# A change to a kernel

A Trainium2 kernel in Tile for eight cores. Each change is traced through the code before it is run; then its result is given, and at the end why.

## The inputs

From the reference program:

~~~python
D_MODEL = 1024
BATCH = 1
SEQ = 256
DEPTH = 2
CHUNK = 64
D_MIX = D_MODEL
D_LRU = D_MIX // 2
LRU_BLOCKS = 8
LRU_BLOCK = D_LRU // LRU_BLOCKS
CONV_WIDTH = 4
LRU_C = 8.0
D_ATTN = D_MIX - D_LRU
HEAD_DIM = 64
N_Q_HEADS = D_ATTN // HEAD_DIM
N_KV_HEADS = 2
Q_PER_KV = N_Q_HEADS // N_KV_HEADS
D_KV = N_KV_HEADS * HEAD_DIM
WINDOW = 128
WINDOW_CHUNKS = WINDOW // CHUNK
BAND = WINDOW_CHUNKS * CHUNK
ROT_DIM = HEAD_DIM // 4
ROPE_THETA = 500000.0
MASK_VALUE = -1e30
OFF_GATE = D_LRU
OFF_Q = 2 * D_LRU
OFF_K = OFF_Q + D_ATTN
OFF_V = OFF_K + D_KV
D_IN = OFF_V + D_KV
D_FF = 2816
N_EXPERTS = 8
TOP_K = 2
D_FF_EXPERT = 2816
MOE_BLOCK = 256
N_DENSE = (DEPTH + 1) // 2
N_MOE = DEPTH // 2
DEEPNORM_ALPHA = (2 * DEPTH) ** 0.25
DEEPNORM_BETA = (8 * DEPTH) ** -0.25
LN_EPS = 1e-5
kernel_name = 'hybrid_rglru_swa_moe_deepnorm'
F32 = jnp.float32
~~~

The reference program's inputs, by name, type and shape, before any split over the cores:

~~~text
x: bfloat16 [1, 256, 1024]
ln1_g: bfloat16 [2, 1024]
ln1_b: bfloat16 [2, 1024]
w_in: bfloat16 [2, 1024, 1792]
conv_w: bfloat16 [2, 4, 512]
conv_b: bfloat16 [2, 512]
lru_wa: bfloat16 [2, 8, 64, 64]
lru_ba: bfloat16 [2, 512]
lru_wx: bfloat16 [2, 8, 64, 64]
lru_bx: bfloat16 [2, 512]
lru_lambda: bfloat16 [2, 512]
attn_sink: bfloat16 [2, 8]
w_out: bfloat16 [2, 1024, 1024]
ln2_g: bfloat16 [2, 1024]
ln2_b: bfloat16 [2, 1024]
ffn_w_gate: bfloat16 [1, 1024, 2816]
ffn_w_up: bfloat16 [1, 1024, 2816]
ffn_w_down: bfloat16 [1, 2816, 1024]
router_w: bfloat16 [1, 1024, 8]
router_b: bfloat16 [1, 8]
exp_w_gate: bfloat16 [1, 8, 1024, 2816]
exp_w_up: bfloat16 [1, 8, 1024, 2816]
exp_w_down: bfloat16 [1, 8, 2816, 1024]
~~~

## The kernel

This version passes the check below.

~~~python
import numpy as np
import ml_dtypes
from concourse import mybir
import concourse.bass as bass
BF = mybir.dt.bfloat16
F32 = mybir.dt.float32
I32 = mybir.dt.int32
ACT = mybir.ActivationFunctionType
ALU = mybir.AluOpType
AX = mybir.AxisListType
RG = [list(range(8))]
ALPHA = 4.0 ** 0.25
EPS = 1e-5
SYNC = mybir.DependencyInfo(mybir.DependencyClass.Sync, mybir.DependencyReason.DATA)
C8 = ("core_a", "core_b", "hbm")
def input_shard_spec():
    return {
        "conv_w": (None, None, C8),
        "conv_b": (None, C8),
        "lru_wa": (None, C8, None, None),
        "lru_ba": (None, C8),
        "lru_wx": (None, C8, None, None),
        "lru_bx": (None, C8),
        "lru_lambda": (None, C8),
        "attn_sink": (None, C8),
        "ffn_w_gate": (None, None, C8),
        "ffn_w_up": (None, None, C8),
        "ffn_w_down": (None, C8, None),
        "exp_w_gate": (None, C8, None, None),
        "exp_w_up": (None, C8, None, None),
        "exp_w_down": (None, C8, None, None),
    }
def _tables():
    fb = np.zeros((128, 704), np.float32)
    fb[:, 0:128] = np.eye(128)
    k = np.arange(128)
    fb[:, 128:256] = (k[:, None] <= k[None, :]).astype(np.float32)
    fb[:, 256:384] = 1.0
    fb[:, 384:640] = np.arange(1, 257)[None, :]
    P = np.zeros((64, 64), np.float32)
    for i in range(8):
        P[i + 8, i] = 1.0
        P[i, i + 8] = 1.0
    fb[64:128, 640:704] = P
    ff = np.zeros((64, 512), np.float32)
    pos = np.arange(256, dtype=np.float32)
    inv = (np.float32(500000.0) ** (-np.arange(0, 16, 2, dtype=np.float32) / np.float32(16))).astype(np.float32)
    ang = (pos[:, None] * inv[None, :]).astype(np.float32)
    c, s = np.cos(ang).T, np.sin(ang).T
    ff[:, 0:256] = 1.0
    ff[0:8, 0:256] = c
    ff[8:16, 0:256] = c
    ff[0:8, 256:512] = -s
    ff[8:16, 256:512] = s
    return fb.astype(ml_dtypes.bfloat16), ff.astype(ml_dtypes.bfloat16)
def kernel(tc, ins, outs):
    with tc.manual_schedule():
        _body(tc, ins, outs)
def _body(tc, ins, outs):
    nc = tc.nc
    V, S, G, T, SP = nc.vector, nc.scalar, nc.gpsimd, nc.tensor, nc.sync
    tb_np, tf_np = _tables()
    tb_d = nc.inline_tensor(tb_np, name="tab_bf")
    tf_d = nc.inline_tensor(tf_np, name="tab_f")
    with tc.sbuf_pool(name="sb", bufs=1) as sb, tc.sbuf_pool(name="tmp", bufs=1) as tmp, \
            tc.psum_pool(name="ps", bufs=8) as pp:
        def bank(dt=F32, name="ps"):
            return pp.tile([128, 512 if dt == F32 else 1024], dt, name=name, tag="ps")
        xtok = sb.tile([128, 2, 1024], BF, name="xtok", tag="xtok")
        tb = sb.tile([128, 704], BF, name="tb")
        cs = sb.tile([128, 512], BF, name="cs")
        ident, U, ones, iota = tb[:, 0:128], tb[:, 128:256], tb[:, 256:384], tb[:, 384:640]
        Pm = tb[64:128, 640:704]
        cosT, sinT = cs[64:128, 0:256], cs[64:128, 256:512]
        onesD = sb.tile([128, 128], BF, name="onesD")
        nonesD = sb.tile([128, 128], BF, name="nonesD")
        dg = sb.tile([64, 8, 64], BF, name="dg")
        aI = sb.tile([128, 128], F32, name="aI")
        dm = sb.tile([128, 256], BF, name="dm")
        dume = sb.tile([1, 2], F32, name="dume")
        win = [sb.tile([128, 8, 320], BF, name="win0", tag="win0"), None]
        wouts = [sb.tile([128, 8, 1024], BF, name="wout0", tag="wout"), None]
        fgu = sb.tile([128, 2, 8, 352], BF, name="fgu", tag="fgu")
        fg, fu = fgu[:, 0], fgu[:, 1]
        fd = sb.tile([128, 3, 1024], BF, name="fd", tag="fd")
        egs, eus, eds = [], [], []
        prm = sb.tile([64, 128], BF, name="prm")
        prmA = sb.tile([10, 64], BF, name="prmA")
        prmB = sb.tile([6, 64], BF, name="prmB")
        wax = sb.tile([64, 4, 64], BF, name="wax")
        snk = sb.tile([1, 2], BF, name="snk")
        rwb = sb.tile([128, 8, 8], BF, name="rwb")
        rbb = sb.tile([1, 8], BF, name="rbb")
        xv = ins["x"][0].rearrange("(t p) f -> p t f", p=128)
        SP.dma_start(out=xtok[:, 0, :], in_=xv[:, 0, :])
        S.dma_start(out=tb[:, 0:128], in_=tb_d[:, 0:128])
        SP.dma_start(out=xtok[:, 1, :], in_=xv[:, 1, :])
        for i, nme in enumerate(("lru_lambda", "lru_ba", "lru_bx")):
            G.dma_start(out=prmB[2 * i:2 * i + 2, :], in_=ins[nme][:, :])
        V.memset(dm[:], 0.0)
        V.memset(dume[:], 1.0)
        pid = nc.partition_id()
        kvh = pid // 4
        win_off = ((0, pid * 64), (1, pid * 64 + 1024), (2, pid * 64 + 512), (3, kvh * 64 + 1536), (4, kvh * 64 + 1664))
        def load_win(l, j):
            w3 = ins["w_in"][l].rearrange("(k p) c -> p k c", p=128)
            jj, off = win_off[j]
            return SP.dma_start(out=win[l][:, :, 64 * jj:64 * jj + 64], in_=w3[:, :, bass.ds(off, 64)])
        for j in range(5):
            load_win(0, j)
        S.activation(dume[:, 1:2], dume[:, 0:1], ACT.Softplus)
        S.dma_start(out=prmA[0:8, :], in_=ins["conv_w"].rearrange("l k p -> (l k) p"))
        S.dma_start(out=prmA[8:10, :], in_=ins["conv_b"][:, :])
        S.dma_start(out=tb[:, 128:704], in_=tb_d[:, 128:704])
        S.dma_start(out=cs[64:128, :], in_=tf_d[:])
        G.dma_start(out=wax[:, 0:2, :], in_=ins["lru_wa"][:, 0].rearrange("l p c -> p l c"))
        G.dma_start(out=wax[:, 2:4, :], in_=ins["lru_wx"][:, 0].rearrange("l p c -> p l c"))
        G.dma_start(out=snk[:], in_=ins["attn_sink"].rearrange("l o -> o l"))
        later = []
        def q(f):
            later.append(f)
        for i, nme in enumerate(("ln1_g", "ln1_b", "ln2_g", "ln2_b")):
            SP.dma_start(out=prm[16 * i:16 * i + 16, :], in_=ins[nme].rearrange("l (k p) -> (l k) p", p=128))
        wv0 = ins["w_out"][0].rearrange("(h r p) c -> h p r c", h=2, p=64)
        for half in range(2):
            SP.dma_start(out=wouts[0][64 * half:64 * half + 64, :, :], in_=wv0[half])
        SP.dma_start(out=rwb[:], in_=ins["router_w"][0].rearrange("(k p) e -> p k e", p=128))
        SP.dma_start(out=rbb[:], in_=ins["router_b"][:, :])
        q(lambda: SP.dma_start(out=fg, in_=ins["ffn_w_gate"][0].rearrange("(k p) c -> p k c", p=128)))
        q(lambda: SP.dma_start(out=fu, in_=ins["ffn_w_up"][0].rearrange("(k p) c -> p k c", p=128)))
        fdv = ins["ffn_w_down"][0]
        q(lambda: SP.dma_start(out=fd[:, 0:2, :], in_=fdv[0:256, :].rearrange("(m p) c -> p m c", p=128)))
        q(lambda: SP.dma_start(out=fd[0:96, 2, :], in_=fdv[256:352, :]))
        win[1] = sb.tile([128, 8, 320], BF, name="win1", tag="win1")
        for j in range(5):
            q(lambda j=j: load_win(1, j))
        def alloc_wout1():
            wouts[1] = sb.tile([128, 8, 1024], BF, name="wout1", tag="wout")
        wv1 = ins["w_out"][1].rearrange("(h r p) c -> h p r c", h=2, p=64)
        for half in range(2):
            for rr in range(2):
                q(lambda half=half, rr=rr: SP.dma_start(out=wouts[1][64 * half:64 * half + 64, 4 * rr:4 * rr + 4, :],
                                                        in_=wv1[half][:, 4 * rr:4 * rr + 4, :]))
        egv = ins["exp_w_gate"][0, 0].rearrange("(k p) c -> p k c", p=128)
        euv = ins["exp_w_up"][0, 0].rearrange("(k p) c -> p k c", p=128)
        edv = ins["exp_w_down"][0, 0].rearrange("(m p) c -> p m c", p=128)
        def load_e(lst, src, c, tag):
            t = sb.tile([128, 8, 256], BF, name=tag, tag=tag)
            lst.append(t)
            return SP.dma_start(out=t[:], in_=src[:, :, 256 * c:256 * c + 256])
        def load_d(c):
            if c == 7:
                eds.append(sb.tile([128, 8, 1024], BF, name="ed_b", tag="wout"))
            elif c == 0:
                eds.append(sb.tile([128, 14, 1024], BF, name="ed_a"))
            t, o = (eds[0], 2 * c) if c < 7 else (eds[1], 2 * c - 14)
            return SP.dma_start(out=t[:, o:o + 2, :], in_=edv[:, 2 * c:2 * c + 2, :])
        for c in range(11):
            q(lambda c=c: load_e(egs, egv, c, f"eg{c}" if c < 9 else ("fd" if c == 9 else "win0")))
            q(lambda c=c: load_e(eus, euv, c, f"eu{c}" if c < 10 else "win1"))
            q(lambda c=c: load_d(c))
        flight = []
        def batch(n, after):
            for _ in range(min(n, len(later))):
                d = later.pop(0)()
                tc.add_manual_dep(d.ins, after.ins.name, SYNC, reason="load window")
                if len(flight) >= 3:
                    tc.add_manual_dep(d.ins, flight[-3].ins.name, SYNC, reason="queue depth")
                flight.append(d)
        def warm(n):
            b = bank()
            for _ in range(n):
                T.matmul(b[:, 0:256], lhsT=dm[:, 0:128], rhs=dm[:], start=True, stop=True)
        def table(func):
            S.activation(dume[:, 1:2], dume[:, 0:1], func)
        warm(13)
        G.memset(onesD[:], 1.0 / 1024.0)
        G.memset(nonesD[:], -1.0 / 1024.0)
        xT0 = sb.tile([128, 8, 8, 32], BF, name="xT0", tag="xT0")
        def x_half(t):
            ba, bb = bank(BF), bank(BF)
            for dt in range(8):
                p_ = ba if dt < 4 else bb
                T.transpose(p_[:, (dt % 4) * 128:(dt % 4) * 128 + 128], xtok[:, t, dt * 128:dt * 128 + 128], ident)
            for eng, p_, k in ((V, ba, 0), (S, bb, 4)):
                src = p_[:, 0:512].rearrange("p (k r n) -> p r k n", k=4, r=4)
                dst = xT0[:, 4 * t:4 * t + 4, k:k + 4, :]
                if eng is V:
                    V.tensor_copy(dst, src)
                else:
                    S.copy(dst, src)
        x_half(0)
        pt = bank(BF)
        T.transpose(pt[0:64, 16:22], prmB[:], ident[0:6, 0:6])
        T.transpose(pt[0:64, 0:10], prmA[:], ident[0:10, 0:10])
        x_half(1)
        cp = sb.tile([64, 16], F32, name="cp")
        V.tensor_copy(cp[:, 10:16], pt[0:64, 16:22])
        V.tensor_copy(cp[:, 0:10], pt[0:64, 0:10])
        sp_ = sb.tile([64, 2], F32, name="sp")
        S.activation(sp_[:], cp[:, 10:12], ACT.Softplus, scale=-1.0)
        table(ACT.Exp)
        np4 = sb.tile([64, 2], F32, name="np4")
        pp4 = sb.tile([64, 2], F32, name="pp4")
        V.tensor_scalar(out=np4[:], in0=sp_[:], scalar1=-4.0, scalar2=None, op0=ALU.mult)
        V.tensor_scalar(out=pp4[:], in0=sp_[:], scalar1=4.0, scalar2=None, op0=ALU.mult)
        hb = sb.tile([64, 4], F32, name="hb")
        V.tensor_scalar(out=hb[:], in0=cp[:, 12:16], scalar1=0.5, scalar2=None, op0=ALU.mult)
        for i in range(8):
            V.tensor_scalar(out=dg[:, i, :], in0=ident[0:64, 0:64], scalar1=cp[:, i:i + 1], scalar2=None, op0=ALU.mult)
        sk8 = sb.tile([1, 2], BF, name="sk8")
        G.tensor_copy(sk8[:], snk[:])
        ones1 = sb.tile([1, 128], BF, name="ones1")
        G.memset(ones1[:], 1.0)
        mrow = sb.tile([1, 128], BF, name="mrow")
        mcol = sb.tile([1, 128], BF, name="mcol")
        G.memset(mrow[:], 0.0)
        G.memset(mrow[:, 0:64], 1.0)
        G.memset(mcol[:], 0.0)
        G.memset(mcol[:, 64:128], -1e30)
        prmT = sb.tile([128, 64], F32, name="prmT")
        xo = sb.tile([128, 8, 32], F32, name="xo0", tag="xfa")
        def late_params():
            V.tensor_scalar(out=aI[:], in0=ident, scalar1=ALPHA, scalar2=None, op0=ALU.mult)
            V.tensor_copy(xo[:], xT0[:, bass.ds(pid, 1), :, :].squeeze(1))
            pt = bank(BF)
            T.transpose(pt[:, 0:64], prm[:], ident[0:64, 0:64])
            V.tensor_copy(prmT[:], pt[:, 0:64])
        def lnp(which, l):
            i = which * 16 + l * 8
            return prmT[:, i:i + 8].unsqueeze(2).to_broadcast([128, 8, 32])
        def k4(ap):
            return ap[:, 0:128].rearrange("p (k n) -> p k n", k=4)
        def residual(xo):
            zs_ = [bank(), bank()]
            for i in range(2):
                T.matmul(zs_[i][:, 0:128], lhsT=aI[:], rhs=xo[:, 4 * i:4 * i + 4, :], start=True, stop=False, skip_group_check=True)
            return zs_
        def layernorm(zp, which, l, out_f, out_b, nwarm, nxt):
            zb = tmp.tile([128, 8, 32], BF, name="zb")
            zq = tmp.tile([128, 8, 32], BF, name="zq")
            zc = tmp.tile([128, 8, 32], F32, name="zc")
            zs = tmp.tile([128, 8, 32], F32, name="zs")
            for i in range(2):
                V.tensor_copy(zb[:, 4 * i:4 * i + 4, :], k4(zp[i]))
                V.tensor_tensor(out=zq[:, 4 * i:4 * i + 4, :], in0=zb[:, 4 * i:4 * i + 4, :], in1=zb[:, 4 * i:4 * i + 4, :], op=ALU.mult)
            st = bank()
            for j, t in enumerate((zb, zq)):
                for k in range(8):
                    T.matmul(st[:, 32 * j:32 * j + 32], lhsT=onesD[:], rhs=t[:, k, :], start=(k == 0), stop=(k == 7))
            for i in range(2):
                for k in range(8):
                    T.matmul(zp[i][:, 0:128], lhsT=nonesD[:], rhs=zb[:, k:k + 1, :].to_broadcast([128, 4, 32]),
                             start=False, stop=(k == 7), skip_group_check=True)
            if nwarm:
                warm(nwarm)
            m2 = tmp.tile([128, 32], F32, name="m2")
            var = tmp.tile([128, 32], F32, name="var")
            V.tensor_copy(m2[:], st[:, 0:32])
            V.tensor_tensor(out=m2[:], in0=m2[:], in1=m2[:], op=ALU.mult)
            V.tensor_tensor(out=var[:], in0=st[:, 32:64], in1=m2[:], op=ALU.subtract)
            V.tensor_scalar(out=var[:], in0=var[:], scalar1=0.0, scalar2=EPS, op0=ALU.max, op1=ALU.add)
            sd = tmp.tile([128, 32], F32, name="sd")
            V.reciprocal(var[:], var[:])
            S.activation(sd[:], var[:], ACT.Sqrt)
            if nxt is not None:
                table(nxt)
            for i in range(2):
                V.tensor_tensor(out=zc[:, 4 * i:4 * i + 4, :], in0=k4(zp[i]), in1=lnp(which, l)[:, 4 * i:4 * i + 4, :], op=ALU.mult)
            for i in range(2):
                V.tensor_tensor(out=zs[:, 4 * i:4 * i + 4, :], in0=zc[:, 4 * i:4 * i + 4, :],
                                in1=sd[:].unsqueeze(1).to_broadcast([128, 4, 32]), op=ALU.mult)
            for i in range(2):
                last = V.tensor_tensor(out=out_b[:, 4 * i:4 * i + 4, :], in0=zs[:, 4 * i:4 * i + 4, :],
                                       in1=lnp(which + 1, l)[:, 4 * i:4 * i + 4, :], op=ALU.add)
            if out_f is not None:
                V.tensor_tensor(out=out_f[:], in0=zs[:], in1=lnp(which + 1, l), op=ALU.add)
            return last
        ring = {}
        def open_cc(bufs, sems):
            ring["cm"] = tc.collective(replica_groups=RG, shared_outs=bufs, sems=sems)
            ring["cc"] = ring["cm"].__enter__()
            ring["sems"] = list(ring["cc"].sems)
        def close_cc():
            ring["cm"].__exit__(None, None, None)
        def exchange2(outs_, ins_, mode, pattern, **kw):
            cc = ring["cc"]
            sems = [ring["sems"].pop(0) for _ in outs_]
            kw[mode] = pattern
            incs = [cc.remote_dma_broadcast_einops(o, i, remote_sem=r, **kw) for o, i, r in zip(outs_, ins_, sems)]
            for o, r, inc in zip(outs_, sems, incs):
                cc.wait_inc(r, inc, acquire=[o])
        def allgather(xT, xb):
            exchange2([xT[:, :, 4 * i:4 * i + 4, :] for i in range(2)], [xb[:, 4 * i:4 * i + 4, :] for i in range(2)],
                      "repeat", "R p k n -> S p R k n")
        gu = []
        def mixer(l, xT, xo, yr, n1, n2):
            w = win[l]
            A, B, Vp = bank(), bank(), bank()
            for i in range(2):
                for dst, o in ((A, 0), (B, 128)):
                    for dt in range(4 * i, 4 * i + 4):
                        mm = T.matmul(dst[:, 0:256], lhsT=w[:, dt, o:o + 128], rhs=xT[:, :, dt, :], start=(dt == 0), stop=(dt == 7))
            batch(n1, mm)
            def vproj(lo, hi):
                for dt in range(lo, hi):
                    T.matmul(Vp[0:64, 0:256], lhsT=w[:, dt, 256:320], rhs=xT[:, :, dt, :], start=(dt == 0), stop=(dt == 7))
            qk = sb.tile([128, 2, 256], BF, name=f"qk{l}", tag="qk")
            gt = sb.tile([64, 256], F32, name=f"gt{l}", tag="gt")
            vs = sb.tile([64, 256], BF, name=f"vs{l}", tag="vs")
            uc = sb.tile([64, 256], BF, name=f"uc{l}", tag="cv")
            ub = sb.tile([64, 256], BF, name=f"ub{l}", tag="ub")
            S.copy(uc[:], A[0:64, 0:256])
            S.activation(qk[64:128, 0, :], A[64:128, 0:256], ACT.Copy, scale=0.125)
            S.copy(qk[64:128, 1, :], B[64:128, 0:256])
            S.copy(gt[:], B[0:64, 0:256])
            cvp = bank()
            for i, k in enumerate((3, 2, 1, 0)):
                T.matmul(cvp[0:64, i:256], lhsT=dg[:, 4 * l + k, :], rhs=uc[:, 0:256 - i], start=(i == 0), stop=(i == 3), skip_group_check=True)
            V.tensor_scalar(out=ub[:], in0=cvp[0:64, 0:256], scalar1=cp[:, 8 + l:9 + l], scalar2=None, op0=ALU.add)
            Rp = bank()
            T.matmul(Rp[64:128, 0:512], lhsT=Pm, rhs=qk[64:128, :, :], start=True, stop=True)
            vproj(0, 2)
            sc = bank()
            for t in range(2):
                T.matmul(sc[:, 256 * t + 128:256 * t + 129], lhsT=ones1[:], rhs=sk8[:, l:l + 1], start=(t == 0), stop=False, skip_group_check=True)
            T.matmul(sc[:, 0:128], lhsT=mrow[:], rhs=mcol[:], start=False, stop=False, skip_group_check=True)
            gp = bank()
            T.matmul(gp[0:64, 0:256], lhsT=wax[:, l, :], rhs=ub[:], start=True, stop=True)
            T.matmul(gp[0:64, 256:512], lhsT=wax[:, 2 + l, :], rhs=ub[:], start=True, stop=True)
            vproj(2, 8)
            la = sb.tile([64, 256], F32, name=f"la{l}", tag="la")
            vtp = bank(BF)
            t1 = sb.tile([128, 2, 256], BF, name=f"rt1{l}", tag="rt1")
            t2 = sb.tile([128, 2, 256], BF, name=f"rt2{l}", tag="rt2")
            qr = sb.tile([128, 2, 256], BF, name=f"qr{l}", tag="qr")
            cb = cosT.unsqueeze(1).to_broadcast([64, 2, 256])
            sbc = sinT.unsqueeze(1).to_broadcast([64, 2, 256])
            V.tensor_tensor(out=t1[64:128], in0=qk[64:128], in1=cb, op=ALU.mult)
            V.tensor_tensor(out=t2[64:128], in0=Rp[64:128, 0:512].rearrange("p (a b) -> p a b", a=2), in1=sbc, op=ALU.mult)
            V.tensor_tensor(out=qr[64:128], in0=t1[64:128], in1=t2[64:128], op=ALU.add)
            g2 = sb.tile([64, 256], F32, name=f"g2{l}", tag="g2")
            G.tensor_tensor(out=g2[:], in0=gt[:], in1=gt[:], op=ALU.mult)
            G.tensor_scalar(out=g2[:], in0=g2[:], scalar1=0.7978845608028654 * 0.044715, scalar2=0.7978845608028654,
                            op0=ALU.mult, op1=ALU.add)
            G.tensor_tensor(out=g2[:], in0=g2[:], in1=gt[:], op=ALU.mult)
            tr = sb.tile([64, 256], F32, name=f"tr{l}", tag="tr")
            ti = sb.tile([64, 256], F32, name=f"ti{l}", tag="ti")
            av = sb.tile([64, 256], F32, name=f"av{l}", tag="av")
            th = sb.tile([64, 256], F32, name=f"th{l}", tag="th")
            vt = sb.tile([128, 3, 64], BF, name=f"vt{l}", tag="vt")
            S.activation(tr[:], gp[0:64, 0:256], ACT.Tanh, scale=0.5, bias=hb[:, l:l + 1])
            V.tensor_scalar(out=la[:], in0=tr[:], scalar1=1.0, scalar2=np4[:, l:l + 1], op0=ALU.add, op1=ALU.mult)
            S.activation(ti[:], gp[0:64, 256:512], ACT.Tanh, scale=0.5, bias=hb[:, 2 + l:3 + l])
            S.copy(vs[:], Vp[0:64, 0:256])
            S.activation(av[:], la[:], ACT.Exp)
            S.activation(th[:], la[:], ACT.Tanh, scale=-1.0)
            T.matmul(sc[:, 0:128], lhsT=qr[64:128, 0, 0:128], rhs=qr[64:128, 1, 0:128], start=False, stop=True, skip_group_check=True)
            T.matmul(sc[0:64, 256:384], lhsT=qr[64:128, 0, 128:192], rhs=qr[64:128, 1, 64:192], start=False, stop=True, skip_group_check=True)
            T.matmul(sc[64:128, 256:384], lhsT=qr[64:128, 0, 192:256], rhs=qr[64:128, 1, 128:256], start=False, stop=True, skip_group_check=True)
            for i, t0 in enumerate((0, 64, 128)):
                T.transpose(vtp[:, 64 * i:64 * i + 64], vs[:, t0:t0 + 128], ident[0:64, 0:64])
            scv = sc[:, 0:512].rearrange("p (a b) -> p a b", a=2)[:, :, 0:129]
            nm = tmp.tile([128, 2], F32, name="nm")
            a2 = sb.tile([64, 256], F32, name=f"a2{l}", tag="a2")
            V.tensor_reduce(out=nm[:], in_=scv, axis=AX.X, op=ALU.max, negate=True)
            V.tensor_copy(vt[:], vtp[:, 0:192].rearrange("p (a b) -> p a b", a=3))
            V.tensor_tensor(out=a2[:], in0=av[:], in1=av[:], op=ALU.mult)
            V.scalar_tensor_tensor(out=a2[:], in0=a2[:], scalar=1.0, in1=th[:], op0=ALU.add, op1=ALU.mult)
            S.activation(g2[:], g2[:], ACT.Tanh)
            pe = tmp.tile([128, 2, 129], BF, name="pe")
            sm = tmp.tile([128, 2], F32, name="sm")
            for t in range(2):
                S.activation(pe[:, t, :], scv[:, t, :], ACT.Exp, scale=1.0, bias=nm[:, t:t + 1], accum_out=sm[:, t:t + 1])
            S.activation(a2[:], a2[:], ACT.Sqrt, scale=0.25)
            G.tensor_scalar(out=g2[:], in0=g2[:], scalar1=0.5, scalar2=0.5, op0=ALU.mult, op1=ALU.add)
            G.tensor_tensor(out=g2[:], in0=g2[:], in1=gt[:], op=ALU.mult)
            V.scalar_tensor_tensor(out=ti[:], in0=ti[:], scalar=1.0, in1=ub[:], op0=ALU.add, op1=ALU.mult)
            V.reciprocal(sm[:], sm[:])
            pm = sb.tile([128, 2, 128], BF, name=f"pm{l}", tag="pm")
            for t in range(2):
                V.tensor_scalar(out=pm[:, t, :], in0=pe[:, t, 0:128], scalar1=sm[:, t:t + 1], scalar2=None, op0=ALU.mult)
            ptp = bank(BF)
            for t in range(2):
                T.transpose(ptp[:, 128 * t:128 * t + 128], pm[:, t, :], ident)
            pT = tmp.tile([128, 256], BF, name="pT")
            V.tensor_copy(pT[:], ptp[:, 0:256])
            yT = sb.tile([128, 256], BF, name=f"yT{l}")
            op = bank()
            T.matmul(op[64:128, 0:128], lhsT=vt[:, 0, :], rhs=pT[:, 0:128], start=True, stop=True)
            T.matmul(op[64:128, 128:192], lhsT=vt[:, 1, :], rhs=pT[:, 128:192], start=True, stop=True)
            T.matmul(op[64:128, 192:256], lhsT=vt[:, 2, :], rhs=pT[:, 192:256], start=True, stop=True)
            if l == 0:
                late_params()
            zp = residual(xo)
            V.tensor_tensor(out=ti[:], in0=ti[:], in1=a2[:], op=ALU.mult)
            h = sb.tile([64, 256], F32, name=f"h{l}", tag="h")
            V.tensor_tensor_scan(out=h[:], data0=av[:], data1=ti[:], initial=0.0, op0=ALU.mult, op1=ALU.add)
            S.copy(yT[64:128, :], op[64:128, 0:256])
            last = V.tensor_tensor(out=yT[0:64, :], in0=h[:], in1=g2[:], op=ALU.mult)
            exchange2([yr[:]], [yT[:].rearrange("p (s n) -> p s n", s=8)], "rearrange", "R p S n -> S p R n")
            batch(n2, last)
            if l == 1:
                for i in range(4):
                    gu.append(bank(name=f"gu{i}"))
                    V.memset(gu[i][:, 256:512], 0.0)
            for dt in range(8):
                for r in range(8):
                    T.matmul(zp[dt // 4][:, 32 * (dt % 4):32 * (dt % 4) + 32], lhsT=wouts[l][:, r, 128 * dt:128 * dt + 128], rhs=yr[:, r, :],
                             start=False, stop=(r == 7), skip_group_check=True)
            return zp
        def reduce_scatter(part, rc, xo, nwarm):
            table(ACT.Sqrt)
            zp = residual(xo)
            warm(nwarm)
            exchange2([rc[:, :, 4 * i:4 * i + 4, :] for i in range(2)], [part[:, :, 4 * i:4 * i + 4, :] for i in range(2)],
                      "rearrange", "R p S k n -> S p R k n")
            for i in range(2):
                for r in range(8):
                    T.matmul(zp[i][:, 0:128], lhsT=ident, rhs=rc[:, r, 4 * i:4 * i + 4, :], start=False, stop=(r == 7), skip_group_check=True)
            return zp
        yr0 = sb.tile([128, 8, 32], BF, name="yr0")
        yr1 = sb.tile([128, 8, 32], BF, name="yr1")
        x1T = sb.tile([128, 8, 8, 32], BF, name="x1T", tag="x1T")
        rcf = sb.tile([128, 8, 8, 32], BF, name="rcf", tag="rc")
        x2T = sb.tile([128, 8, 8, 32], BF, name="x2T", tag="x2T")
        open_cc([yr0[:], x1T[:], rcf[:], x2T[:]], 7)
        zp = mixer(0, xT0, xo, yr0, 1, 4)
        alloc_wout1()
        x1f = sb.tile([128, 8, 32], F32, name="x1f", tag="xfb")
        x1b = sb.tile([128, 8, 32], BF, name="x1b")
        last = layernorm(zp, 0, 0, x1f, x1b, 20, ACT.Silu)
        allgather(x1T, x1b)
        batch(9, last)
        hT = sb.tile([128, 3, 256], BF, name="hT")
        gbs = [bank() for _ in range(3)]
        def gate_up0(m, lo, hi):
            M = 128 if m < 2 else 96
            for dst, wt in ((0, fg), (256, fu)):
                for dt in range(lo, hi):
                    T.matmul(gbs[m][0:M, dst:dst + 256], lhsT=wt[:, dt, 128 * m:128 * m + M], rhs=x1T[:, :, dt, :],
                             start=(dt == 0 and dst == 0), stop=(dt == 7), skip_group_check=True)
        for m in range(3):
            gate_up0(m, 0, 4)
        for m in range(3):
            M = 128 if m < 2 else 96
            gate_up0(m, 4, 8)
            sg = tmp.tile([128, 256], F32, name="sg")
            S.activation(sg[0:M], gbs[m][0:M, 0:256], ACT.Silu)
            V.tensor_tensor(out=hT[0:M, m, :], in0=sg[0:M], in1=gbs[m][0:M, 256:512], op=ALU.mult)
        part0 = sb.tile([128, 8, 8, 32], BF, name="part0", tag="xtok")
        obs = [bank() for _ in range(4)]
        for m in range(3):
            M = 128 if m < 2 else 96
            for dt in range(8):
                T.matmul(obs[dt // 2][:, 256 * (dt % 2):256 * (dt % 2) + 256], lhsT=fd[0:M, m, 128 * dt:128 * dt + 128], rhs=hT[0:M, m, :],
                         start=(m == 0 and dt % 2 == 0), stop=(m == 2), skip_group_check=True)
        for j in range(4):
            ov = obs[j][:].rearrange("p (k s n) -> p s k n", k=2, s=8)
            if j % 2 == 0:
                S.copy(part0[:, :, 2 * j:2 * j + 2, :], ov)
            else:
                last = V.tensor_copy(part0[:, :, 2 * j:2 * j + 2, :], ov)
        zp = reduce_scatter(part0, rcf, x1f, 14)
        batch(4, last)
        x2f = sb.tile([128, 8, 32], F32, name="x2f", tag="xfa")
        x2b = sb.tile([128, 8, 32], BF, name="x2b")
        last = layernorm(zp, 2, 0, x2f, x2b, 20, ACT.Exp)
        allgather(x2T, x2b)
        close_cc()
        batch(7, last)
        x3t = sb.tile([128, 2, 1024], BF, name="x3t", tag="x1T")
        gall = sb.tile([128, 2, 8], F32, name="gall")
        open_cc([yr1[:], x3t[:], gall[:]], 6)
        zp = mixer(1, x2T, x2f, yr1, 0, 4)
        x3f = sb.tile([128, 8, 32], F32, name="x3f", tag="xfb")
        x3b = sb.tile([128, 8, 32], BF, name="x3b")
        layernorm(zp, 0, 1, x3f, x3b, 0, ACT.Silu)
        x3l = sb.tile([128, 8, 32], BF, name="x3l")
        V.tensor_tensor(out=x3l[:], in0=x3f[:], in1=x3b[:], op=ALU.subtract)
        def token_major(src, name):
            o = sb.tile([128, 256], BF, name=name)
            for i in range(2):
                xtp = bank(BF)
                for dt in range(4 * i, 4 * i + 4):
                    j, h = dt // 2, dt % 2
                    T.transpose(xtp[32 * j:32 * j + 32, 128 * h:128 * h + 128], src[:, dt, :], ident)
                S.copy(o[64 * i:64 * i + 64], xtp[64 * i:64 * i + 64, 0:256])
            return o
        x3o = token_major(x3b, "x3o")
        exchange2([x3t[:, :, 256 * j:256 * j + 256] for j in range(4)], [x3o[32 * j:32 * j + 32, :] for j in range(4)],
                  "repeat", "R (a p) f -> S (R p) a f", sizes={"a": 2})
        lg = bank()
        T.matmul(lg[0:32, 0:8], lhsT=ones1[:, 0:32], rhs=rbb[:], start=True, stop=False)
        for i, t in enumerate((x3b, x3l)):
            for dt in range(8):
                T.matmul(lg[0:32, 0:8], lhsT=t[:, dt, :], rhs=rwb[:, dt, :], start=False, stop=(i == 1 and dt == 7))
        m8 = tmp.tile([32, 8], F32, name="m8")
        V.max(out=m8[:], in_=lg[0:32, 0:8])
        nh = tmp.tile([32, 1], F32, name="nh")
        V.tensor_scalar(out=nh[:], in0=m8[:, 0:1], scalar1=m8[:, 1:2], scalar2=-0.5, op0=ALU.add, op1=ALU.mult)
        msk = tmp.tile([32, 8], F32, name="msk")
        V.tensor_scalar(out=msk[:], in0=lg[0:32, 0:8], scalar1=m8[:, 1:2], scalar2=None, op0=ALU.is_ge)
        gth = tmp.tile([32, 8], F32, name="gth")
        S.activation(gth[:], lg[0:32, 0:8], ACT.Tanh, bias=nh[:], scale=1.0)
        gw = sb.tile([32, 8], F32, name="gw")
        last3 = V.scalar_tensor_tensor(out=gw[:], in0=gth[:], scalar=1.0, in1=msk[:], op0=ALU.add, op1=ALU.mult)
        exchange2([gall[:]], [gw[:]], "repeat", "R (a p) f -> S (R p) a f", sizes={"a": 2})
        close_cc()
        batch(99, last3)
        eh = sb.tile([128, 22, 256], BF, name="eh", tag="fgu")
        ssb = [sb.tile([128, 256], F32, name=f"ssb{i}", tag=("av", "th", "a2", "h")[i]) for i in range(4)]
        for i in range(4):
            G.memset(ssb[i][:], 0.0)
        yTt = sb.tile([128, 8, 256], BF, name="yTt", tag="xtok")
        G.memset(yTt[:], 0.0)
        gs = tmp.tile([128, 2], F32, name="gs")
        mk = tmp.tile([128, 2], BF, name="mk")
        V.tensor_scalar(out=mk[:], in0=gall[:, :, bass.ds(pid, 1)].squeeze(2), scalar1=0.0, scalar2=None, op0=ALU.is_gt)
        V.tensor_copy(gs[:], gall[:, :, bass.ds(pid, 1)].squeeze(2))
        cb_ = bank()
        T.matmul(cb_[:, 0:2], lhsT=U, rhs=mk[:], start=True, stop=False)
        T.matmul(cb_[:, 1:2], lhsT=ones, rhs=mk[:, 0:1], start=False, stop=True)
        T.matmul(cb_[0:1, 8:9], lhsT=ones[:, 0:1], rhs=mk[:, 0:1], start=True, stop=False)
        T.matmul(cb_[0:1, 8:9], lhsT=ones[:, 0:1], rhs=mk[:, 1:2], start=False, stop=True)
        cnt = tmp.tile([1, 1], I32, name="cnt")
        V.tensor_scalar(out=cnt[:], in0=cb_[0:1, 8:9], scalar1=1.0, scalar2=None, op0=ALU.max)
        pmk = tmp.tile([128, 2], F32, name="pmk")
        V.tensor_tensor(out=pmk[:], in0=cb_[:, 0:2], in1=mk[:], op=ALU.mult)
        Gm = sb.tile([128, 2, 256], BF, name="Gm", tag="g2")
        for a in range(2):
            V.tensor_scalar(out=Gm[:, a, :], in0=iota, scalar1=pmk[:, a:a + 1], scalar2=None, op0=ALU.is_equal)
        shp = {}
        for e in (T, S, V):
            n = e.value_load(cnt[0:1, 0:1], min_val=1, max_val=256)
            r0, r1_ = e.shape_register(0), e.shape_register(1)
            e.move_shape([r0], [[(1, n), (1, 1), (1, 1), (1, 1)]])
            if e is not T:
                e.move_shape([r1_], [[(1, n), (256, 2), (1, 1), (1, 1)]])
            shp[e] = (r0, r1_)
        def d1(e, ap):
            return ap.shape_from_register(shp[e][0])
        def d2(e, ap):
            return ap.shape_from_register(shp[e][1])
        xg = sb.tile([128, 8, 256], BF, name="xg", tag="xT0")
        for j in range(4):
            for i in range(2):
                dt = 2 * j + i
                for a in range(2):
                    T.matmul(d1(T, gu[j][:, 256 * i:256 * i + 256]), lhsT=x3t[:, a, 128 * dt:128 * dt + 128], rhs=d1(T, Gm[:, a, :]),
                             start=(a == 0), stop=(a == 1))
            gv = gu[j][:].rearrange("p (k n) -> p k n", k=2)
            e = V if j % 2 else S
            f = V.tensor_copy if j % 2 else S.copy
            if j % 2:
                V.tensor_copy(d2(V, xg[:, 2 * j:2 * j + 2, :]), d2(V, gv))
            else:
                S.activation(d2(S, xg[:, 2 * j:2 * j + 2, :]), d2(S, gv), ACT.Copy)
        SW = sb.tile([128, 2, 256], BF, name="SW", tag="cv")
        for a in range(2):
            V.tensor_scalar(out=SW[:, a, :], in0=iota, scalar1=pmk[:, a:a + 1], scalar2=gs[:, a:a + 1], op0=ALU.is_equal, op1=ALU.mult)
        stp = bank(BF)
        for ct in range(2):
            for a in range(2):
                T.transpose(stp[:, ct * 256 + a * 128:ct * 256 + a * 128 + 128], SW[:, a, 128 * ct:128 * ct + 128], ident)
        ST = sb.tile([128, 2, 256], BF, name="ST", tag="tr")
        for ct in range(2):
            S.activation(ST[:, ct, :].rearrange("p (r a n) -> p a r n", r=8, a=2),
                         stp[:, ct * 256:ct * 256 + 256].rearrange("p (a r n) -> p a r n", a=2, r=8), ACT.Copy, scale=0.5)
        acc = [bank(name=f"acc{i}") for i in range(4)]
        def gate_up(m):
            gb = gu[m % 4]
            for dst, wl in ((0, egs), (256, eus)):
                for dt in range(8):
                    T.matmul(d1(T, gb[:, dst:dst + 256]), lhsT=wl[m // 2][:, dt, 128 * (m % 2):128 * (m % 2) + 128], rhs=d1(T, xg[:, dt, :]),
                             start=(dt == 0), stop=(dt == 7))
            s_ = ssb[m % 4]
            S.activation(d1(S, s_[:]), d1(S, gb[:, 0:256]), ACT.Silu)
            V.tensor_tensor(out=eh[:, m, :], in0=s_[:], in1=gb[:, 256:512], op=ALU.mult)
        def down(m):
            for dt in range(8):
                T.matmul(d1(T, acc[dt // 2][:, 256 * (dt % 2):256 * (dt % 2) + 256]), lhsT=(eds[0][:, m, :] if m < 14 else eds[1][:, m - 14, :])[:, 128 * dt:128 * dt + 128],
                         rhs=d1(T, eh[:, m, :]), start=(m == 0 and dt % 2 == 0), stop=(m == 21), skip_group_check=True)
        LAG = 2
        for m in range(22 + LAG):
            if m < 22:
                gate_up(m)
            if m >= LAG:
                down(m - LAG)
        for j in range(4):
            av_ = acc[j][:].rearrange("p (k n) -> p k n", k=2)
            if j % 2:
                V.tensor_copy(d2(V, yTt[:, 2 * j:2 * j + 2, :]), d2(V, av_))
            else:
                S.activation(d2(S, yTt[:, 2 * j:2 * j + 2, :]), d2(S, av_), ACT.Copy)
        yc = sb.tile([128, 2, 1024], BF, name="yc", tag="x1T")
        for ct in range(2):
            yp = bank(BF)
            for dt in range(8):
                T.transpose(yp[:, 128 * dt:128 * dt + 128], yTt[:, dt, 128 * ct:128 * ct + 128], ident)
            if ct:
                V.tensor_copy(yc[:, ct, :], yp[:])
            else:
                S.copy(yc[:, ct, :], yp[:])
        part1 = sb.tile([128, 8, 8, 32], BF, name="part1", tag="xtok")
        for j in range(4):
            ob = bank()
            for i in range(2):
                dt = 2 * j + i
                for ct in range(2):
                    T.matmul(ob[:, 256 * i:256 * i + 256], lhsT=yc[:, ct, 128 * dt:128 * dt + 128], rhs=ST[:, ct, :],
                             start=(ct == 0), stop=(ct == 1))
            ov = ob[:].rearrange("p (k s n) -> p s k n", k=2, s=8)
            if j % 2 == 0:
                V.tensor_copy(part1[:, :, 2 * j:2 * j + 2, :], ov)
            else:
                S.copy(part1[:, :, 2 * j:2 * j + 2, :], ov)
        rcm = sb.tile([128, 8, 8, 32], BF, name="rcm", tag="rc")
        open_cc([rcm[:]], 2)
        zp = reduce_scatter(part1, rcm, x3f, 14)
        close_cc()
        x4b = sb.tile([128, 8, 32], BF, name="x4b")
        layernorm(zp, 2, 1, None, x4b, 0, None)
        x4o = token_major(x4b, "x4o")
        fin = sb.tile([128, 8, 256], BF, name="fin", tag="rc")
        ov = outs[0][0].rearrange("(r p) (j f) -> j p r f", p=32, j=4)
        open_cc([fin[:]], 2)
        exchange2([fin[64 * i:64 * i + 64] for i in range(2)], [x4o[64 * i:64 * i + 64] for i in range(2)],
                  "repeat", "R p f -> S p R f")
        close_cc()
        for j in range(4):
            (SP if j % 2 else S).dma_start(out=ov[j], in_=fin[32 * j:32 * j + 32])
~~~

## The check

Each version is built for the chip and then run in the instruction-level simulator with its race detector on. The run must end, and the outputs must be finite and agree with the reference within bounds. A version can fail by a data race, a semaphore race, a deadlock, NaN or inf, wrong values, a read of memory that it has not written, or a refusal by the build. The simulator fills memory that was never written with NaN and refuses most reads of bytes that still belong to an earlier tile. Tile gives a tile its slot at its first write; tiles of one tag take their slots in the order in which the code first writes them, while other ready work may be reordered; a deadlock over slots is found when the kernel is built.

## Change 1, to the kernel above

~~~diff
--- before.py
+++ after.py
@@ -79,7 +79,8 @@
         dm = sb.tile([128, 256], BF, name="dm")
         dume = sb.tile([1, 2], F32, name="dume")
         win = [sb.tile([128, 8, 320], BF, name="win0", tag="win0"), None]
-        wouts = [sb.tile([128, 8, 1024], BF, name="wout0", tag="wout"), None]
+        wrow_ = sb.tile([128, 2, 1024], BF, name="wrow", tag="wrow")
+        wrow = [wrow_[:, l] for l in range(2)]
         fgu = sb.tile([128, 2, 8, 352], BF, name="fgu", tag="fgu")
         fg, fu = fgu[:, 0], fgu[:, 1]
         fd = sb.tile([128, 3, 1024], BF, name="fd", tag="fd")
@@ -121,9 +122,10 @@
             later.append(f)
         for i, nme in enumerate(("ln1_g", "ln1_b", "ln2_g", "ln2_b")):
             SP.dma_start(out=prm[16 * i:16 * i + 16, :], in_=ins[nme].rearrange("l (k p) -> (l k) p", p=128))
-        wv0 = ins["w_out"][0].rearrange("(h r p) c -> h p r c", h=2, p=64)
-        for half in range(2):
-            SP.dma_start(out=wouts[0][64 * half:64 * half + 64, :, :], in_=wv0[half])
+        def load_wrow(l, h):
+            return SP.dma_start(out=wrow[l][64 * h:64 * h + 64, :], in_=ins["w_out"][l][bass.ds(pid * 64 + 512 * h, 64), :])
+        load_wrow(0, 0)
+        load_wrow(0, 1)
         SP.dma_start(out=rwb[:], in_=ins["router_w"][0].rearrange("(k p) e -> p k e", p=128))
         SP.dma_start(out=rbb[:], in_=ins["router_b"][:, :])
         q(lambda: SP.dma_start(out=fg, in_=ins["ffn_w_gate"][0].rearrange("(k p) c -> p k c", p=128)))
@@ -134,13 +136,8 @@
         win[1] = sb.tile([128, 8, 320], BF, name="win1", tag="win1")
         for j in range(5):
             q(lambda j=j: load_win(1, j))
-        def alloc_wout1():
-            wouts[1] = sb.tile([128, 8, 1024], BF, name="wout1", tag="wout")
-        wv1 = ins["w_out"][1].rearrange("(h r p) c -> h p r c", h=2, p=64)
-        for half in range(2):
-            for rr in range(2):
-                q(lambda half=half, rr=rr: SP.dma_start(out=wouts[1][64 * half:64 * half + 64, 4 * rr:4 * rr + 4, :],
-                                                        in_=wv1[half][:, 4 * rr:4 * rr + 4, :]))
+        for h in range(2):
+            q(lambda h=h: load_wrow(1, h))
         egv = ins["exp_w_gate"][0, 0].rearrange("(k p) c -> p k c", p=128)
         euv = ins["exp_w_up"][0, 0].rearrange("(k p) c -> p k c", p=128)
         edv = ins["exp_w_down"][0, 0].rearrange("(m p) c -> p m c", p=128)
@@ -150,14 +147,14 @@
             return SP.dma_start(out=t[:], in_=src[:, :, 256 * c:256 * c + 256])
         def load_d(c):
             if c == 7:
-                eds.append(sb.tile([128, 8, 1024], BF, name="ed_b", tag="wout"))
+                eds.append(sb.tile([128, 8, 1024], BF, name="ed_b"))
             elif c == 0:
                 eds.append(sb.tile([128, 14, 1024], BF, name="ed_a"))
             t, o = (eds[0], 2 * c) if c < 7 else (eds[1], 2 * c - 14)
             return SP.dma_start(out=t[:, o:o + 2, :], in_=edv[:, 2 * c:2 * c + 2, :])
         for c in range(11):
             q(lambda c=c: load_e(egs, egv, c, f"eg{c}" if c < 9 else ("fd" if c == 9 else "win0")))
-            q(lambda c=c: load_e(eus, euv, c, f"eu{c}" if c < 10 else "win1"))
+            q(lambda c=c: load_e(eus, euv, c, f"eu{c}" if c < 9 else ("wrow" if c == 9 else "win1")))
             q(lambda c=c: load_d(c))
         flight = []
         def batch(n, after):
@@ -294,7 +291,15 @@
             exchange2([xT[:, :, 4 * i:4 * i + 4, :] for i in range(2)], [xb[:, 4 * i:4 * i + 4, :] for i in range(2)],
                       "repeat", "R p k n -> S p R k n")
         gu = []
-        def mixer(l, xT, xo, yr, n1, n2):
+        def spread(part, obs):
+            for j in range(4):
+                ov = obs[j][:].rearrange("p (k s n) -> p s k n", k=2, s=8)
+                if j % 2 == 0:
+                    S.copy(part[:, :, 2 * j:2 * j + 2, :], ov)
+                else:
+                    last = V.tensor_copy(part[:, :, 2 * j:2 * j + 2, :], ov)
+            return last
+        def mixer(l, xT, xo, rc, n1, n2):
             w = win[l]
             A, B, Vp = bank(), bank(), bank()
             for i in range(2):
@@ -390,48 +395,52 @@
             T.matmul(op[64:128, 0:128], lhsT=vt[:, 0, :], rhs=pT[:, 0:128], start=True, stop=True)
             T.matmul(op[64:128, 128:192], lhsT=vt[:, 1, :], rhs=pT[:, 128:192], start=True, stop=True)
             T.matmul(op[64:128, 192:256], lhsT=vt[:, 2, :], rhs=pT[:, 192:256], start=True, stop=True)
+            S.copy(yT[64:128, :], op[64:128, 0:256])
+            table(ACT.Sqrt)
+            obs = [bank() for _ in range(4)]
+            def wout(lo, last):
+                for dt in range(8):
+                    T.matmul(obs[dt // 2][:, 256 * (dt % 2):256 * (dt % 2) + 256], lhsT=wrow[l][lo:lo + 64, 128 * dt:128 * dt + 128],
+                             rhs=yT[lo:lo + 64, :], start=(not last and dt % 2 == 0), stop=last, skip_group_check=True)
+            wout(64, False)
             if l == 0:
                 late_params()
-            zp = residual(xo)
             V.tensor_tensor(out=ti[:], in0=ti[:], in1=a2[:], op=ALU.mult)
             h = sb.tile([64, 256], F32, name=f"h{l}", tag="h")
             V.tensor_tensor_scan(out=h[:], data0=av[:], data1=ti[:], initial=0.0, op0=ALU.mult, op1=ALU.add)
-            S.copy(yT[64:128, :], op[64:128, 0:256])
-            last = V.tensor_tensor(out=yT[0:64, :], in0=h[:], in1=g2[:], op=ALU.mult)
-            exchange2([yr[:]], [yT[:].rearrange("p (s n) -> p s n", s=8)], "rearrange", "R p S n -> S p R n")
+            V.tensor_tensor(out=yT[0:64, :], in0=h[:], in1=g2[:], op=ALU.mult)
+            wout(0, True)
+            part = sb.tile([128, 8, 8, 32], BF, name=f"partm{l}", tag="xtok")
+            last = spread(part, obs)
+            zp = reduce_scatter(part, rc, xo, 0)
             batch(n2, last)
             if l == 1:
                 for i in range(4):
                     gu.append(bank(name=f"gu{i}"))
                     V.memset(gu[i][:, 256:512], 0.0)
-            for dt in range(8):
-                for r in range(8):
-                    T.matmul(zp[dt // 4][:, 32 * (dt % 4):32 * (dt % 4) + 32], lhsT=wouts[l][:, r, 128 * dt:128 * dt + 128], rhs=yr[:, r, :],
-                             start=False, stop=(r == 7), skip_group_check=True)
             return zp
         def reduce_scatter(part, rc, xo, nwarm):
-            table(ACT.Sqrt)
             zp = residual(xo)
-            warm(nwarm)
+            if nwarm:
+                warm(nwarm)
             exchange2([rc[:, :, 4 * i:4 * i + 4, :] for i in range(2)], [part[:, :, 4 * i:4 * i + 4, :] for i in range(2)],
                       "rearrange", "R p S k n -> S p R k n")
             for i in range(2):
                 for r in range(8):
                     T.matmul(zp[i][:, 0:128], lhsT=ident, rhs=rc[:, r, 4 * i:4 * i + 4, :], start=False, stop=(r == 7), skip_group_check=True)
             return zp
-        yr0 = sb.tile([128, 8, 32], BF, name="yr0")
-        yr1 = sb.tile([128, 8, 32], BF, name="yr1")
+        rc0 = sb.tile([128, 8, 8, 32], BF, name="rc0", tag="eg8")
+        rc1 = sb.tile([128, 8, 8, 32], BF, name="rc1", tag="eu8")
         x1T = sb.tile([128, 8, 8, 32], BF, name="x1T", tag="x1T")
         rcf = sb.tile([128, 8, 8, 32], BF, name="rcf", tag="rc")
         x2T = sb.tile([128, 8, 8, 32], BF, name="x2T", tag="x2T")
-        open_cc([yr0[:], x1T[:], rcf[:], x2T[:]], 7)
-        zp = mixer(0, xT0, xo, yr0, 1, 4)
-        alloc_wout1()
+        open_cc([rc0[:], x1T[:], rcf[:], x2T[:]], 8)
+        zp = mixer(0, xT0, xo, rc0, 11, 3)
         x1f = sb.tile([128, 8, 32], F32, name="x1f", tag="xfb")
         x1b = sb.tile([128, 8, 32], BF, name="x1b")
         last = layernorm(zp, 0, 0, x1f, x1b, 20, ACT.Silu)
         allgather(x1T, x1b)
-        batch(9, last)
+        batch(6, last)
         hT = sb.tile([128, 3, 256], BF, name="hT")
         gbs = [bank() for _ in range(3)]
         def gate_up0(m, lo, hi):
@@ -455,24 +464,20 @@
             for dt in range(8):
                 T.matmul(obs[dt // 2][:, 256 * (dt % 2):256 * (dt % 2) + 256], lhsT=fd[0:M, m, 128 * dt:128 * dt + 128], rhs=hT[0:M, m, :],
                          start=(m == 0 and dt % 2 == 0), stop=(m == 2), skip_group_check=True)
-        for j in range(4):
-            ov = obs[j][:].rearrange("p (k s n) -> p s k n", k=2, s=8)
-            if j % 2 == 0:
-                S.copy(part0[:, :, 2 * j:2 * j + 2, :], ov)
-            else:
-                last = V.tensor_copy(part0[:, :, 2 * j:2 * j + 2, :], ov)
+        last = spread(part0, obs)
+        table(ACT.Sqrt)
         zp = reduce_scatter(part0, rcf, x1f, 14)
-        batch(4, last)
+        batch(2, last)
         x2f = sb.tile([128, 8, 32], F32, name="x2f", tag="xfa")
         x2b = sb.tile([128, 8, 32], BF, name="x2b")
         last = layernorm(zp, 2, 0, x2f, x2b, 20, ACT.Exp)
         allgather(x2T, x2b)
         close_cc()
-        batch(7, last)
+        batch(6, last)
         x3t = sb.tile([128, 2, 1024], BF, name="x3t", tag="x1T")
         gall = sb.tile([128, 2, 8], F32, name="gall")
-        open_cc([yr1[:], x3t[:], gall[:]], 6)
-        zp = mixer(1, x2T, x2f, yr1, 0, 4)
+        open_cc([rc1[:], x3t[:], gall[:]], 7)
+        zp = mixer(1, x2T, x2f, rc1, 0, 3)
         x3f = sb.tile([128, 8, 32], F32, name="x3f", tag="xfb")
         x3b = sb.tile([128, 8, 32], BF, name="x3b")
         layernorm(zp, 0, 1, x3f, x3b, 0, ACT.Silu)
@@ -617,6 +622,7 @@
                 S.copy(part1[:, :, 2 * j:2 * j + 2, :], ov)
         rcm = sb.tile([128, 8, 8, 32], BF, name="rcm", tag="rc")
         open_cc([rcm[:]], 2)
+        table(ACT.Sqrt)
         zp = reduce_scatter(part1, rcm, x3f, 14)
         close_cc()
         x4b = sb.tile([128, 8, 32], BF, name="x4b")
~~~

### Trace

1. Hunks in order.
 - `wouts[0]` gives way to `wrow_` [128, 2, 1024] BF, tag "wrow", with views `wrow[0]` and `wrow[1]`.
 - The `w_out[0]` loads become `load_wrow(0, 0)` and `load_wrow(0, 1)`, with row offset `pid * 64 + 512 * h`.
 - The queue drops four `wout1` loads and gains two `load_wrow(1, h)`.
 - `ed_b` gets its own tag, and the eu tile for c = 9 uses tag "wrow".
 - `spread` is new and `mixer` takes `rc`. Its tail becomes a local product into four banks `obs`, a `partm{l}` tile on tag "xtok", and `reduce_scatter`.
 - `reduce_scatter` loses its `table` and guards `warm`.
 - `yr0/yr1` become `rc0/rc1` on tags "eg8"/"eu8". Semaphore counts go 7 to 8 and 6 to 7, and the batch counts change.
 - `table(ACT.Sqrt)` goes to the callers.

2. Is `wrow` indexed correctly? The old view `(h r p)` with h=2, p=64 has rows 512h+64r+p. Core r=pid makes rows 64·pid of the LRU half in `yT[0:64]` and rows 512+64·pid of the attention half in `yT[64:128]`. `load_wrow` puts those rows at partitions 64h..64h+63. For pid=7, h=1 the range is 960..1023, inside 1024. Summing the eight cores' products gives the old sum over r. The index closes.

3. Space per partition. Tag "wout" was 8·1024·2 = 16384 B and carried `ed_b`, which now takes 16384 B of its own. "wrow" is 2·1024·2 = 4096 B. The eu tile for c=9 (8·256·2 = 4096 B) leaves its own tag and fits "wrow". `yr0/yr1` (512 B each) go. `rc0/rc1` are 8·8·32·2 = 4096 B, the size of eg8/eu8, and `partm` equals `xtok`. The net is 1024 B less.

4. Load queue by hand: 4 (fg, fu, fd twice) + 5 win1 + 2 wrow = 11, then 33 expert loads.
 - `mixer(0, ..., 11, 3)` pops the 11 after the projections, then c=0.
 - `batch(6, last)` pops c=1,2. `batch(2, last)` pops eg3, eu3.
 - The next `batch(6, last)` pops d3, c=4 whole, eg5, eu5.
 - Mixer 1 pops d5, eg6, eu6. `batch(99, last3)` pops d6 onward.
 
 Could eg8 precede `rc0`, or eu8 precede `rc1`, in tag order? No: both load in `batch(99, last3)`, after the second `close_cc()` and after both reductions read the receive buffers. Could eu9 overwrite `wrow[1]`? It too is in the last batch, after mixer 1's `wout(0, True)`. The load of `wrow[1]` is issued in mixer 0 and writes the other half of the tile. Loads for win1 and fgu come before their consumers in program order.

5. Semaphores. The first collective uses two for `rc0`, two for `x1T`, two for `rcf`, two for `x2T`: 8, matching `open_cc(..., 8)`. The second uses two for `rc1`, four for `x3t`, one for `gall`: 7. The third and fourth still pop two each. No `pop(0)` meets an empty list, and each increment has its own wait.

6. Tag "xtok" is first written as xtok, partm0, part0, partm1, yTt, part1. `partm0` waits for the `x_half` transposes, long done. New here: `part0` reuses a send source while the same collective is open. Can it overwrite bytes still being sent? The release of `partm0` depends on all its accessors, the two remote sends included. Separately, `part0` is computed from all of `x1T`; a peer sends its `x1b` only after its `rc0` has received this core's part. Delivery to every peer thus precedes the new write. How the collective reports local send completion is not printed, but the data chain supports the order and shows no cycle. `partm1` follows `part0` by the same reasoning through `x2T`.

7. PSUM slots, eight of them. At `obs` the older tiles A, B, Vp, cvp, Rp, sc, gp, vtp and ptp have had their last reads coded; `op` lives until `S.copy(yT[64:128, :], ...)`. Then obs (4), the `late_params` bank and zp (2) make at most 8 with `op`. In layer 1, after `spread` frees obs, zp (2) + gu (4) + st (1) = 7. No slot wait points forward.

8. Accumulation in `obs`. `wout(64, False)`: dt=0 has start and clears bank 0's bits, writing columns 0:256. dt=1 lacks start, finds clear bits at 256:512 and overwrites. dt=6 and 7 do the same in the last bank. `wout(0, True)` has no start and adds on set bits. All 512 columns of each bank are written before `spread` reads them.

9. Row tiles: `wout(64, ...)` has K=64 at row 64 and `wout(0, ...)` K=64 at row 0, into the same banks. The Trainium skill's PSUM page warns that TensorE writes from different row tiles into one bank at the same time collide. Can they coincide? The sequence on banks is 0,0,1,1,2,2,3,3 from row 64, then 0,0,1,1,2,2,3,3 from row 0. Eight 256-column matmuls separate the two writes of one column range. If `yT[0:64]` is ready early, row-0 dt=0 (bank 0) may overlap row-64 dt=7 (bank 3), which is a different bank. The row-0 write to bank 3 is dt=6, behind six serial matmuls in its own tile. The TensorE page states that matmuls start and complete in program order, so the row-64 dt=7 write is finished by then. Layer 0 also has the `prm` transpose between. Timing separates them, though no semaphore does; a detector demanding a semaphore would object. The suspicion closes on order and distance, with some residue.

10. Operand legality. `lhsT` and `rhs` both start at partition 64 or both at 0, output starts at 0 with M=128, N=256 fp32 within a bank. `spread` reads PSUM on ScalarE and VectorE into bf16 SBUF, with no GpSimd touch. `ov` [128, 8, 2, 32] matches `part[:, :, 2j:2j+2, :]`.

11. Engine order for a cycle: T runs `op`, S copies `yT[64:]`, T runs `wout(64)`. V's `late_params` waits for T's transpose, T's `wout(0)` waits for V's `yT[0:64]`, and `spread` waits for T. `reduce_scatter` is bound in `_body` before `mixer` is called, and `residual(xo)` follows `late_params`, so `aI` and `xo` are written. All edges run forward.

12. Values. `rc[:, r, 4i:4i+4, :]` through `ident` adds [128, 128] into `zp[i]`, in the k-by-n layout that `k4` reads. The new rounding is eight bf16 partials per mixer; the dense FFN already reduces that way. Router selection could shift for a near tie, a small numeric risk. Every `reduce_scatter` is preceded by a Sqrt `table` in its caller, a timing matter only.

13. Weighing: no certain fault was found. The riskiest new access is the pair of row tiles into `obs`, closed by the dt order of `wout` with eight matmuls between equal banks. Next is `part0` over `partm0`, closed by the `x1T` dependence. A pass is forecast, with a PSUM conflict the likeliest alternative.

Verdict before the run: it passes the check (chance of passing: 77 in 100).

### Result

The version failed with a data race.

~~~text
concourse.bass_interp.WorkerRaceCondition: Worker process crashed during simulation: 1 (exit code 1), 2 (exit code 1), 3 (exit code 1), 4 (exit code 1), 5 (exit code 1), 6 (exit code 1), 7 (exit code 1), 8 (exit code 1)
Worker 1 raised bass_rust.PsumBankConflict: PSUM bank conflict (core 0): PE WRITE(ps_875) and the earlier PE WRITE(ps_875) both use PSUM bank 3, partitions 0-31, and nothing orders them: the earlier instruction is PE instruction #728 and engine PE is only synchronized with PE instructions through #724. PSUM collision: two Tensor Engine matmuls from different row tiles (stationary operands at SBUF partitions 64 and 0, tiling mode 64x128) write the same PSUM bank quadrant (partitions 0-127 and 0-127) without ordering. The PE array runs different row tiles of one tiling mode concurrently; on trn2 [cut]
Prior Instruction I-880 :  PE Matmult out=[dt.float32@ps_875_set+256:[[512, 128], [1, 256]]] in=[dt.bfloat16@yT1_868_set+16384:[[256, 64], [1, 256]], dt.bfloat16@wrow_115_set+132224:[[2048, 64], [1, 128]]] start_tensor_calc=False stop_tensor_calc=False tile_size=(64, 128) tile_position=(64, 0) ldweights=False  layer=timed_kernel
Current Instruction I-891 :  PE Matmult wait:S[DVE_88]>=93 out=[dt.float32@ps_875_set:[[512, 128], [1, 256]]] in=[dt.bfloat16@yT1_868_set:[[256, 64], [1, 256]], dt.bfloat16@wrow_115_set+1024:[[2048, 64], [1, 128]]] start_tensor_calc=False stop_tensor_calc=True tile_size=(64, 128) tile_position=(0, 0) ldweights=False  layer=timed_kernel
Prior Instruction Traceback:
File "kernel.py", line 58, in kernel
_body(tc, ins, outs)
File "kernel.py", line 480, in _body
zp = mixer(1, x2T, x2f, rc1, 0, 3)
File "kernel.py", line 405, in mixer
wout(64, False)
File "kernel.py", line 403, in wou
~~~

## Trying a fix

Step 9 found this pair but trusted distance. PE #728, I-880, is `wout(64, False)` at dt=1; I-891 is `wout(0, True)` at dt=0. Both write ps_875, bank 3, while PE is synchronized only through #724. One K=128 matmul per dt removes the row tiles in both layers.

~~~diff
--- before.py
+++ after.py
@@ -399,9 +399,4 @@
             table(ACT.Sqrt)
             obs = [bank() for _ in range(4)]
-            def wout(lo, last):
-                for dt in range(8):
-                    T.matmul(obs[dt // 2][:, 256 * (dt % 2):256 * (dt % 2) + 256], lhsT=wrow[l][lo:lo + 64, 128 * dt:128 * dt + 128],
-                             rhs=yT[lo:lo + 64, :], start=(not last and dt % 2 == 0), stop=last, skip_group_check=True)
-            wout(64, False)
             if l == 0:
                 late_params()
@@ -410,5 +405,7 @@
             V.tensor_tensor_scan(out=h[:], data0=av[:], data1=ti[:], initial=0.0, op0=ALU.mult, op1=ALU.add)
             V.tensor_tensor(out=yT[0:64, :], in0=h[:], in1=g2[:], op=ALU.mult)
-            wout(0, True)
+            for dt in range(8):
+                T.matmul(obs[dt // 2][:, 256 * (dt % 2):256 * (dt % 2) + 256], lhsT=wrow[l][:, 128 * dt:128 * dt + 128],
+                         rhs=yT[:], start=True, stop=True)
             part = sb.tile([128, 8, 8, 32], BF, name=f"partm{l}", tag="xtok")
             last = spread(part, obs)
~~~

Each output range of `obs` now gets one matmul over all 128 rows, after both halves of `yT` are written, so no second row tile exists and nothing accumulates. SBUF and semaphore counts stay; the four banks open later, after the `late_params` bank, so at most 8 slots are held. The run had reached layer 1, so layer 0's exchange and `part0` over `partm0` likely stand. What remains is a fault further on, around `rc1` or the late loads, or bounds on values. Chance of passing: 84 in 100.

The patched version passed the check.

The run confirms that one K=128 matmul per `dt` closes the conflict in the simulator, and no second fault stopped the run; it was not run on a chip. The patch cures the fault and keeps the local product with its reduce-scatter. It gives up the overlap that `wout(64, False)` offered: the attention half now waits for `yT[0:64, :]`. A wait that orders `wout(0, True)` after the row-64 matmuls would be another way to mend it; that was not tried. No run tested the change's other hunks alone.

## Why change 1 failed

The rule is on the Trainium skill's PSUM page: different row tiles must not access one bank at the same time, and software must order them. Disjoint columns do not help.

In layer 0, `late_params` likely supplies the order: its `prm` transpose follows `wout(64, False)` on PE, `V.tensor_copy(prmT[:], pt[:, 0:64])` waits for that transpose, and the `yT[0:64, :]` write follows on VectorE.

Overlapping writes of this kind raise error 1004 on a chip. Whether these would overlap is unclear.

The trace in hindsight. Step 9 went wrong. It restated the warning, then closed it with "the TensorE page states that matmuls start and complete in program order" and "Timing separates them, though no semaphore does". The PSUM page asks for synchronization between row tiles, and the TensorE page's packing section shows them running concurrently, so distance on the queue was no ordering for the check.

Its count was off as well: seven matmuls, not eight, lie between the two writes of one column range. Step 13 repeats the error with "eight matmuls between equal banks": in layer 1, six lie between the last row-64 write and the first row-0 write of one bank.

It also noted "Layer 0 also has the `prm` transpose between" without asking what layer 1 has. `if l == 0:` guards the call of `late_params()`. With l = 1 no PE instruction that VectorE waits on comes between the two `wout` calls, so the wait on `yT[0:64, :]` proves nothing about the row-64 matmuls. The patched version needs no such proof, since no second row tile writes these banks' sums.

The recounts of space, load queue and semaphores in steps 3 to 5 hold.

To carry over. When matmuls from different row tiles of one tiling mode, such as K=64 operands at SBUF partitions 64 and 0, write the same PSUM bank and quadrant, whether or not they accumulate or share columns, look in every layer for a semaphore chain from the first row tile's writes to the second's, or an explicit drain between them. Program order on TensorE does not count as one for the detector.
